# A change to a kernel

A Trainium2 kernel in raw Bass. Each change is traced through the code before it is run; then its result is given, and at the end why.

## The inputs

From the reference program:

~~~python
D_MODEL = 2048
BATCH = 1
SEQ = 256
DEPTH = 1
CTX_LEN = 256
GRID_W = 64
ATTN_HEADS = 8
ATTN_HEAD_DIM = 64
ATTN_VALUE_DIM = 2 * ATTN_HEAD_DIM
ATTN_WIDTH = ATTN_HEADS * ATTN_VALUE_DIM
QK_WIDTH = 2 * ATTN_HEADS * ATTN_HEAD_DIM
ROPE_THETA = 10000.0
Q_BLOCK = 128
POOL_WINDOWS = (2, 4, 8, 16)
POOL_GROUPS = len(POOL_WINDOWS)
POOL_WIDTH = D_MODEL // 2
POOL_GROUP_DIM = POOL_WIDTH // POOL_GROUPS
N_BRANCHES = 2
D_FF = 4 * D_MODEL
EPS = 1e-6
Q_OFF = 0
K_OFF = Q_OFF + QK_WIDTH
V_OFF = K_OFF + QK_WIDTH
P_OFF = V_OFF + ATTN_WIDTH
G_OFF = P_OFF + POOL_WIDTH
IN_WIDTH = G_OFF + N_BRANCHES * D_MODEL
DEPTH_2 = 2
N_MIXERS = 3
HEAD_DIM = 64
ROPE_DIM = HEAD_DIM // 4
ROPE_THETA_2 = 500000.0
NORM_EPS = 1e-5
A_HEADS = D_MODEL // HEAD_DIM
A_KV_HEADS = A_HEADS // 8
A_GROUP = A_HEADS // A_KV_HEADS
A_WIDTH = A_HEADS * HEAD_DIM
A_KV_WIDTH = A_KV_HEADS * HEAD_DIM
A_IN = 2 * A_WIDTH + 2 * A_KV_WIDTH
A_WINDOW = 128
A_QBLOCK = 128
B_HEADS = D_MODEL // HEAD_DIM
def setup_inputs(seed=0):
    out = dict(first_inputs(seed))
    for name, value in second_inputs(seed + 1).items():
        if name != "x":
            out[name + "_2"] = value
    return out
def setup_inputs(seed=0):
    import zlib
    import numpy as np
    out = dict(_drawn_inputs(seed))
    spreads = {}
    factors = {'q_norm_w': 4.414,
     'k_norm_w': 3.638,
     'lambda_q1': 8.0,
     'lambda_q2': 3.935,
     'norm_w_2': 8.0,
     'final_norm_w_2': 2.784,
     'a_sinks_2': 8.0,
     'b_cmp_k_pos_2': 8.0,
     'b_cmp_k_w1_2': 3.632,
     'b_cmp_k_w2_2': 3.637,
     'b_cmp_v_pos_2': 6.603}
    for name, (base, spread) in spreads.items():
        noise = np.random.default_rng([zlib.crc32(name.encode()), seed]).standard_normal(out[name].shape)
        drawn = base * np.exp(spread * noise) if base else spread * noise
        out[name] = __import__('jax').numpy.asarray(drawn.astype(out[name].dtype))
    for name, factor in factors.items():
        out[name] = (out[name] * factor).astype(out[name].dtype)
    return out
~~~

## The kernel

This version passes the check below. Parts that the changes do not touch are left out, as marked.

~~~python
from contextlib import ExitStack
import concourse.bass as bass
import concourse.mybir as mybir
import numpy as np
F32, F32R, I32 = mybir.dt.float32, mybir.dt.float32r, mybir.dt.int32
ACT = mybir.ActivationFunctionType
ALU = mybir.AluOpType
AX = mybir.AxisListType
P = 128
D = 2048
KT = D // P
NW = 512
UK = 4
L = 256
T = L // P
HEADS1, VD = 8, 128
W1 = 1024
EPS1, EPS2 = 1e-6, 1e-5
LAM_INIT = 0.8 - 0.6
HD = 64
KVG = 4
# ... lines 22 to 29 left out
UNIT, GROUP = {}, {}
UNITS = _g = 0
for _name, _nu, _ng in PHASES:
    UNIT[_name], GROUP[_name] = UNITS, _g
# ... lines 34 to 53 stand in the diff
for _e in range(4):
    for _i in CONDITIONS_MLP:
        LOADED_BEHIND[UNIT["mlp"] + 16 * _e + _i] += ["sum"]
LOADS = CONDITIONS_FIRST * ["mod"]
for _u in range(UNITS):
# ... lines 59 to 64 left out
BUILD = {}
_b = 0
# ... lines 67 to 73 stand in the diff
OUT_ORDER = [(0, 0), (0, 1), (0, 2), (1, 0), (1, 1), (1, 2), (0, 3), (1, 3)] + [(n, k) for n in (2, 3) for k in range(4)]
OUT_DONE = {6: 0, 7: 1, 11: 2, 15: 3}
# ... lines 76 to 82 stand in the diff
         12: ("turn", "b_ks"), 13: ("norm", 1), 14: ("turn", "b_kw"), 15: ("turn", "b_q2")}
def plus(base, step, i):
    return base if i is None else base + step * i
def dit_kernel(nc, a, out):
    ctx = ExitStack()
    sb = lambda n, s, d=F32: ctx.enter_context(nc.sbuf_tensor(n, s, d))
    sem = lambda n: ctx.enter_context(nc.semaphore(n))
    v3 = lambda ap, n: ap.rearrange("p (t n) -> p t n", n=n)
    raw = sb("raw", [P, 4, UK, NW])
    whi = sb("whi", [P, 2, UK, NW], F32R)
    wlo = sb("wlo", [P, 2, UK, NW], F32R)
    xhi = sb("xhi", [P, KT, L], F32R)
    xlo = sb("xlo", [P, KT, L], F32R)
    with nc.sbuf_tensor("hhi", [P, 8, L], F32R) as hhi, nc.sbuf_tensor("hlo", [P, 8, L], F32R) as hlo:
        pass
    qkv = sb("qkv", [P, 10240])
    with nc.sbuf_tensor("front", [P, 8192], F32), nc.sbuf_tensor("ghi", [P, KT, L], F32R) as ghi, \
            nc.sbuf_tensor("glo", [P, KT, L], F32R) as glo:
        pass
    with nc.sbuf_tensor("front2", [P, 12288], F32), nc.sbuf_tensor("chi", [P, 4, L], F32R) as chi, \
            nc.sbuf_tensor("clo", [P, 4, L], F32R) as clo:
        pass
    arena = sb("arena", [P, 16384])
    res, rows, big = arena[:, 0:4096], arena[:, 4096:8192], arena[:, 8192:16384]
    res3, rows3 = v3(res, D), v3(rows, D)
    ident = sb("ident", [P, P])
    cols1 = sb("cols1", [P, P])
    cols2 = sb("cols2", [P, V_END])
    modcol = sb("modcol", [P, 64])
# ... lines 112 to 116 left out
    mean, rstd, neghalf = sb("mean", [P, 12]), sb("rstd", [P, 12]), sb("neghalf", [P, 12])
    lam = sb("lam", [P, 8])
    m8, s8 = sb("m8", [P, 2, 8]), sb("s8", [P, 2, 8])
# ... lines 120 to 124 left out
    vec1, vec2 = big[:, 2048:2176], big[:, 2176:2304]
    lamv = v3(big[:, 2304:2560], HD)
    qkw = v3(big[:, 2560:2688], HD)
    qkws = v3(big[:, 2688:2816], HD)
    rcos, rsin = v3(big[:, 2816:3200], HD), v3(big[:, 3200:3584], HD)
    posf, ang, angk, invf = (v3(big[:, 3584 + 16 * n:3600 + 16 * n], ROT) for n in range(4))
# ... lines 131 to 136 stand in the diff
    front_out = {("q", 0): qk6[:, 0:2], ("k", 0): qk6[:, 2:4], ("k", 1): qk6[:, 4:6], ("v", 0): v1[:, 0:2], ("v", 1): v1[:, 2:4],
                 ("u", 0): u_rows}
    gates = v3(big, 2 * D)
# ... lines 140 to 142 left out
    band = rows[:, 2048:4096].rearrange("p (s g n) -> p s g n", s=2, g=4)
    poolw = big[:, 6144:8192].rearrange("p (g c n) -> p g c n", g=4, c=2)
    cosw, sinw = v3(tab[:, 0:384], HD), v3(tab[:, 384:768], HD)
# ... lines 146 to 155 stand in the diff
    cond_sum, ones = qkv[:, 4096:6144], sel[:, 0:P]
    mix_tile = lambda kt: 2 * (kt // 4) + kt % 2 + 8 * (kt % 4 // 2)
# ... lines 158 to 204 left out
    acc = ctx.enter_context(nc.psum_tensor("acc", [P, 4, NW], F32))
    turn = ctx.enter_context(nc.psum_tensor("turn", [P, 2, NW], F32))
    aux = ctx.enter_context(nc.psum_tensor("aux", [P, 2, NW], F32))
# ... lines 208 to 210 left out
    hi_ready, lo_ready = sem("hi_ready"), sem("lo_ready")
    units_used, cond_used, shared_done = sem("units_used"), sem("cond_used"), sem("shared_done")
    acc_freed = sem("acc_freed")
    turned = sem("turned")
    hi_rounded, xt_ready = sem("hi_rounded"), sem("xt_ready")
    act_chain, dve_chain = sem("act_chain"), sem("dve_chain")
    params_in, setup_turned, cols_ready = sem("params_in"), sem("setup_turned"), sem("cols_ready")
    silu_exp, modw_ready = sem("silu_exp"), sem("modw_ready")
    sumsq_ready, mean_ready, rstd_ready = sem("sumsq_ready"), sem("mean_ready"), sem("rstd_ready")
# ... lines 220 to 225 stand in the diff
    slab_ready, slab_turned, slabT_ready = sem("slab_ready"), sem("slab_turned"), sem("slabT_ready")
    scores1, max1, exp1, attn1 = sem("scores1"), sem("max1"), sem("exp1"), sem("attn1")
    attn_turned, attnT_ready, head_out, head_done = sem("attn_turned"), sem("attnT_ready"), sem("head_out"), sem("head_done")
    head_sq = sem("head_sq")
    cond_summed, norm_columns, norm_taken = sem("cond_summed"), sem("norm_columns"), sem("norm_taken")
    y_done, y_ready, head_turned, headT_ready, up_hi, up_ready = (sem(n) for n in (
        "y_done", "y_ready", "head_turned", "headT_ready", "up_hi", "up_ready"))
    first_rows_done, first_rows_added = sem("first_rows_done"), sem("first_rows_added")
    x_in = [sem(f"x_in{n}") for n in range(4)]
# ... lines 235 to 252 left out
        b, rows = FRONT_PRODUCTS[p % 12]
# ... lines 254 to 256 left out
        (quarter, n) = divmod(p, 12)
        b, rows = FRONT_PRODUCTS[n]
        if FRONT[b][0] in "kv" and rows == 0:
# ... lines 260 to 279 left out
    def _(sp):
        count = {"load": 0, "plain": 0, "mod": 0, "sum": 0}
        def load(kind, src, narrow=False):
# ... lines 283 to 303 left out
        def load_unit(src, narrow=False):
# ... lines 305 to 313 left out
                for k in range(4):
                    load_unit(w[k * 512:(k + 1) * 512, c0 + j * NW:c0 + (j + 1) * NW])
# ... lines 316 to 327 stand in the diff
        for j in range(4):
            for k in range(4):
# ... lines 330 to 351 left out
        for t, half, through, n in ((0, 0, final_act, 1), (0, 1, final_act, 2), (1, 0, final_dve, 1), (1, 1, final_act, 3)):
            cols = slice(half * W1, (half + 1) * W1)
            sp.wait_ge(through, n)
            sp.dma_start(out[t * P:(t + 1) * P, cols], rows3[:, t, cols]).then_inc(out_sent, 16)
        sp.wait_ge(out_sent, 64)
# ... lines 357 to 365 stand in the diff
            (vec2[V_NORM_A:V_POOL, :], a["norm_w"].rearrange("l (r n) -> (l r) n", n=P)),
            (vec2[V_POOL:V_SUBLN, :], a["pool_scale"].rearrange("(r n) -> r n", n=P)),
# ... lines 368 to 382 stand in the diff
            pool.tensor_tensor(rstd_o, mean_o, neghalf[:, 0:1], ALU.pow).then_inc(rstd_ready, 1)
        def root(n, width, i=None, per=0, first=0):
# ... lines 385 to 391 stand in the diff
        pool.dma_start(poolw, a["pool_w"].rearrange("g (c p) n -> p g c n", p=P)).then_inc(pool_in, 16)
        root(RMS["att1"], 12)
# ... lines 394 to 402 left out
        for n in range(4):
            cols = slice(n * NW, (n + 1) * NW)
# ... lines 405 to 414 left out
        at = ATTN["a"]
# ... lines 416 to 442 left out
    def _(act):
# ... lines 444 to 446 left out
        def split_halves(first, n, i=None, per=0, loads=0):
            loads = loads or per
            for k, half in ((h // 2, h % 2) for h in range(first, first + n)):
                if k < UNITS:
                    n = LOAD_OF_UNIT[k]
                    if half == 0:
                        act.wait_ge(raw_in[n % 4], plus(16 * (n // 4 + 1), 4 * loads, i))
                    if k >= 2:
                        act.wait_ge(units_used, plus(2 * k - 3 + half, 2 * per, i))
                    on = slice(half * UK // 2, (half + 1) * UK // 2)
                    act.activation(whi[:, k % 2, on], raw[:, n % 4, on], ACT.Copy).then_inc(hi_ready, 1)
        def split(u, n, i=None, per=0, loads=0):
            split_halves(2 * u, 2 * n, i, per, loads)
        def group_done(last, i=None, per=0):
# ... lines 461 to 463 left out
        def build(g, k, dst, scale=None, shift=None, i=None, per=0):
            bank = turn[:, g % 2, :]
# ... lines 466 to 473 left out
            else:
                if g % 8 >= 2:
                    act.wait_ge(xt_ready, g - 1)
                for n in range(2):
                    ins = act.activation(mtmp[:, g % 2, n * L:(n + 1) * L], bank[:, n * L:(n + 1) * L],
# ... lines 479 to 497 stand in the diff
            act.activation(modrow1, aux[:, 0, :], ACT.Copy).then_inc(modrow_ready, 1)
        def front_build(n):
            quarter, rows, pair = n // 4, n // 2 % 2, n % 2
            scale, shift = ((scale_x, shift_x), (scale_ctx, shift_ctx))[rows]
            dst = (xhi[:, 4 * quarter + 2 * pair:4 * quarter + 2 * pair + 2, :], chi[:, 2 * pair:2 * pair + 2, :])[rows]
            act.wait_ge(turned, n + 1)
            act.wait_ge(cond_ready, quarter + 1)
            if n >= 2:
                act.wait_ge(xt_ready, n - 1)
            if rows:
                act.wait_ge(units_used, 16 * quarter)
            for c in range(2):
                kt = 4 * quarter + 2 * pair + c
                ins = act.activation(mtmp[:, n % 2, c * L:(c + 1) * L], turn[:, n % 2, c * L:(c + 1) * L], ACT.Identity,
                                     scale=scale[:, kt:kt + 1], bias=shift[:, kt:kt + 1])
            link(ins)
            act.activation(dst.rearrange("p k n -> p (k n)"), mtmp[:, n % 2, :], ACT.Copy).then_inc(hi_rounded, 1)
        def take_product(p):
            front_done(act, p)
# ... lines 517 to 528 stand in the diff
                products = [12 * quarter + p for p, (c, _) in enumerate(FRONT_PRODUCTS) if c == b]
                if quarter == 0 and len(products) == 2:
                    take_product(products[0])
# ... lines 532 to 542 stand in the diff
                if quarter == 1 and b == 0:
                    act.wait_ge(lam_sum, 1)
                    act.activation(lam[:, 2:4], lam[:, 0:2], ACT.Exp).then_inc(lam_done, 1)
# ... lines 546 to 548 left out
                if quarter == 3 and b in (3, 4):
                    for n in range(2 * (b - 3), 2 * (b - 3) + 2):
                        act.wait_ge(pooled, n + 1)
                        act.activation(dT[:, 2 * n:2 * n + 2, :].rearrange("p k n -> p (k n)"), turn[:, n % 2, :], ACT.Copy)\
                           .then_inc(pooled_copied, 1)
        u0, g0 = UNIT["att"], GROUP["att"]
# ... lines 555 to 571 left out
        for h in range(HEADS1):
            act.wait_ge(slab_turned, 1 + (h + 1))
            act.activation(slabT, aux_flat[:, 0:768], ACT.Copy).then_inc(slabT_ready, 1)
            def exponentials(t):
                act.wait_ge(max1, plus(t + 1, T, h))
# ... lines 577 to 580 left out
            def copy_probs(t):
                act.wait_ge(attn_turned, plus(t + 1, T, h))
# ... lines 583 to 589 stand in the diff
                copy_pool(h)
# ... lines 591 to 612 left out
        u0 = UNIT["up"]
# ... lines 614 to 644 left out
        u0 = 2 * UNIT["mlp"]
# ... lines 646 to 658 left out
        def quarter(e, u0, b0, loads=16):
# ... lines 660 to 702 left out
        u0 = UNIT["a_in"]
# ... lines 704 to 781 left out
        u0, g0 = UNIT["b_att"], GROUP["b_att"]
# ... lines 783 to 850 left out
    def _(dve):
# ... lines 852 to 854 left out
        def split_halves(first, n, i=None, per=0):
            for k, half in ((h // 2, h % 2) for h in range(first, first + n)):
                if k < UNITS:
                    on = slice(half * UK // 2, (half + 1) * UK // 2)
                    dve.wait_ge(hi_ready, plus(2 * k + 1 + half, 2 * per, i))
                    dve.tensor_tensor(wlo[:, k % 2, on], raw[:, LOAD_OF_UNIT[k] % 4, on], whi[:, k % 2, on].bitcast(F32), ALU.subtract)\
                       .then_inc(lo_ready, 1)
        def split(u, n, i=None, per=0):
            split_halves(2 * u, 2 * n, i, per)
        def group_done(last, i=None, per=0):
# ... lines 865 to 867 left out
        def build(g, k, hi, lo, scale=None, shift=False, i=None, per=0):
# ... lines 869 to 880 left out
        def left_operand_of_conditions():
            sc = silu_c[:, :, :].rearrange("p c k -> p k c")
            dve.memset(cflat[:, 2 * KT:], 0.0).then_inc(modw_ready, 1)
            dve.tensor_copy(cvec, sc).then_inc(modw_ready, 1)
        def mean_of_blocks(t, sums, eps):
            dve.wait_ge(sumsq_ready, sums)
            link(dve.tensor_reduce(mean[:, t:t + 1], sq_part[:, t:t + 1], AX.X, ALU.add))
# ... lines 888 to 899 stand in the diff
            at = (0 if shift else 32) + 8 * quarter
            dve.wait_ge(modcol_ready, 1 + m + 1)
            dve.tensor_copy(modcol[:, at:at + 8], aux[:, 1, 0:8]).then_inc(modcol_taken, 1)
            if shift:
                k0, k1 = 4 * quarter, 4 * quarter + 4
                dve.wait_ge(modcol_taken, 1 + m + 1)
                dve.wait_ge(cols_ready, 2)
                for c, (sc, sh) in enumerate(((scale_x, shift_x), (scale_ctx, shift_ctx))):
                    link(dve.tensor_tensor(sc[:, k0:k1], mc[:, c, 16 + k0:16 + k1], cols1[:, 16 + k0:16 + k1], ALU.add))
                    link(dve.scalar_tensor_tensor(sc[:, k0:k1], sc[:, k0:k1], 1.0, cols2[:, V_NORM1 + k0:V_NORM1 + k1], ALU.add,
                                                  ALU.mult))
                    ins = dve.tensor_tensor(sh[:, k0:k1], mc[:, c, k0:k1], cols1[:, k0:k1], ALU.add)
                ins.then_inc(cond_ready, 1)
        def front_build(n):
            to = 2 * (n % 2) + (0 if n // 2 % 2 else 4 * (n // 4))
            hi, lo = (chi, clo) if n // 2 % 2 else (xhi, xlo)
            dve.wait_ge(hi_rounded, n + 1)
            flat = lambda x: x[:, to:to + 2, :].rearrange("p k n -> p (k n)")
            dve.tensor_tensor(flat(lo), mtmp[:, n % 2, :], flat(hi).bitcast(F32), ALU.subtract).then_inc(xt_ready, 1)
# ... lines 919 to 957 left out
        def prepare(h, i, root):
            src = qk6[:, :, bass.ds(h * P, P)]
            dve.wait_ge(rstd_ready, root)
            link(dve.tensor_tensor(pairs_of(slab), pairs_of(src),
                                   bc(rstd[:, 0:12].rearrange("p (s c) -> p s c", c=2).unsqueeze(3), [P, 6, 2, HD]), ALU.mult), i)
            sw = sinw.rearrange("p s (f two d) -> p s f two d", f=2, two=2)
            for c in range(2):
                for two in range(2):
                    ins = dve.tensor_tensor(halves(slab2)[:, :, c, :, two, :], halves(slab)[:, :, c, :, 1 - two, :],
                                            sw[:, :, :, two, :], ALU.mult)
            link(ins, i)
            link(dve.tensor_tensor(pairs_of(slab), pairs_of(slab), bc(cosw.unsqueeze(2), [P, 6, 2, HD]), ALU.mult), i)
            dve.tensor_tensor(slab, slab, slab2, ALU.add).then_inc(slab_ready, 1)
# ... lines 971 to 986 left out
        norm_summed = 0
        def sum_for_norm(count):
            for c in range(norm_summed, norm_summed + count):
                if c >= 8 and c % 4 == 0:
                    dve.wait_ge(norm_columns, c // 4 - 1)
                sum_rows(norm_sums[c // 4], SUM["norm"] + c, c % 4, range(UK))
            return norm_summed + count
        take_front_condition(0)
        take_front_condition(1)
        front_build(0)
# ... lines 997 to 1020 stand in the diff
                    dve.wait_ge(lam_done, 1)
                    link(dve.tensor_tensor(lam[:, 4:5], lam[:, 2:3], lam[:, 3:4], ALU.subtract))
                    link(dve.tensor_scalar(lam[:, 5:6], lam[:, 4:5], LAM_INIT, None, ALU.add))
# ... lines 1024 to 1043 stand in the diff
                dve.scalar_tensor_tensor(prob[:, 0, :], prob[:, 0, :], s8[:, 0, 0:1], prob[:, 1, :], ALU.mult, ALU.subtract)\
                   .then_inc(attn1, 1)
            def output(t):
                root = RMS["att1"] + (2 if last else 3) + t
                dve.wait_ge(head_sq, 1 + (plus(t + 1, T, h)))
                link(dve.tensor_tensor_reduce(out=osq, in0=orow[:, t, :], in1=orow[:, t, :], scale=1.0, scalar=0.0, op0=ALU.mult,
                                              op1=ALU.add, accum_out=mean_o), i)
                dve.tensor_scalar(mean_o, mean_o, 1.0 / VD, EPS1, ALU.mult, ALU.add).then_inc(mean_ready, 1)
                dve.wait_ge(rstd_ready, plus(root, 3, h))
                ins = dve.tensor_scalar(orow[:, t, :], orow[:, t, :], rstd_o, 1.0 - LAM_INIT, ALU.mult, ALU.mult)
                if t == 0:
# ... lines 1055 to 1073 stand in the diff
            output(1)
        with dve.Fori(0, HEADS1 - 1) as h:
# ... lines 1076 to 1081 left out
        dve.wait_ge(norm_taken, 1)
# ... lines 1083 to 1186 left out
        def quarter(e, u0, g0, b0, s0, last=False, conditions=False):
# ... lines 1188 to 1336 left out
                dve.tensor_copy(at["probT"][q % 2][:, 512:512 + 2 * keys], turn[:, 1, 0:2 * keys]).then_inc(probsT_ready[1], 1)
# ... lines 1338 to 1473 left out
        cols = slice(3 * NW, 4 * NW)
# ... lines 1475 to 1486 left out
        dve.wait_ge(rstd_ready, RMS["final"] + 2)
        dve.tensor_scalar(rows3[:, 1, 0:W1], rows3[:, 1, 0:W1], rstd[:, 1:2], None, ALU.mult).then_inc(final_dve, 1)
    @block.tensor
    def _(pe):
        for signal, n in ((modcol_ready, 1), (slab_turned, 1)):
            pe.sem_inc(signal, n)
        def multiply(u, k, k_units, bank0, k_first=0, hi=xhi, lo=xlo, i=None, per=0, tiles=range(UK), used=True, tile=lambda kt: kt,
# ... lines 1494 to 1509 stand in the diff
        def last_units(u, bank0, hi, lo, tile=lambda kt: kt, between=None):
            for t in range(T):
# ... lines 1512 to 1517 left out
        def product(u0, g, k_units, k_first=0, hi=xhi, lo=xlo, built=None, i=None, per=0, g_count=0, g_per=0):
# ... lines 1519 to 1524 left out
        def condition(c, k, bank):
            n = LOAD_OF_COND[c]
            pe.wait_ge(raw_in[n % 4], 16 * (n // 4 + 1))
            for kk in range(UK):
                kt = UK * k + kk
# ... lines 1530 to 1536 left out
        def front_columns(m):
            pe.wait_ge(modrow_ready, m + 1)
            pe.wait_ge(modcol_taken, 1 + m)
# ... lines 1540 to 1550 stand in the diff
            quarter, src, pair = n // 4, (res3, rows3)[n // 2 % 2], n % 2
            if n >= 2:
                pe.wait_ge(xt_ready, n - 1)
            for k in range(2):
                for t in range(T):
                    kt = 4 * quarter + 2 * pair + k
                    mm = pe.transpose(turn[:, n % 2, k * L + t * P:k * L + (t + 1) * P], src[:, t, kt * P:(kt + 1) * P], ident[:, :])
            mm.then_inc(turned, 1)
        def turn_rows(name, src, pairs=range(8), i=None, per=0, ready=None):
# ... lines 1560 to 1572 left out
        def first_group(name, build, src, hi=xhi, lo=xlo, ready=None):
# ... lines 1574 to 1582 left out
        def turned_groups(name, count, build, src):
            first_group(name, build, src)
            product(UNIT[name] + 4, GROUP[name] + 1, 4, built=built(build), g_count=GROUP[name] + 1)
            groups(name, count // 2 - 1, first=2, build=build)
        def groups(name, turns, first=0, build=None):
            with pe.Fori(0, turns) as i:
# ... lines 1589 to 1610 stand in the diff
                pe.wait_ge(acc_freed, p - 1)
            for part in range(2):
                pe.wait_ge(xt_ready, 4 * quarter + 2 * rows + part + 1)
                hi, lo, k_first = (chi, clo, 0) if rows else (xhi, xlo, 4 * quarter)
# ... lines 1615 to 1632 stand in the diff
                pe.wait_ge(pool_in, 16)
# ... lines 1634 to 1646 left out
        u0, g0 = UNIT["att"], GROUP["att"]
# ... lines 1648 to 1665 left out
        for h in range(HEADS1):
# ... lines 1667 to 1676 left out
            def turn_probs(t):
                pe.wait_ge(attn1, plus(t + 1, T, h))
                for k in range(4):
                    mm = pe.transpose(aux[:, 0, k * P:(k + 1) * P], prob[:, 0, k * P:(k + 1) * P], ident[:, :])
                mm.then_inc(attn_turned, 1)
            def output(t):
                pe.wait_ge(attnT_ready, plus(t + 1, T, h))
                pe.wait_ge(head_sq, 1 + plus(t, T, h))
# ... lines 1685 to 1697 stand in the diff
            fill(0)
            pe.wait_ge(slabT_ready, h + 1)
            scores(0)
            if h < 4:
# ... lines 1702 to 1707 stand in the diff
            fill(2)
# ... lines 1709 to 1713 left out
        u0, g0 = UNIT["up"], GROUP["up"]
        def sum_rows(b):
            pe.wait_ge(cond_summed, SUM["gates"] + (4 * b + 4 if b < 4 else 32))
            pe.wait_ge(modcol_taken, 1 + CONDITIONS1 + (b if b < 4 else b - 1))
            total, bank = (gate_sum[b % 2], 1) if b < 4 else (cond_sum[:, (b - 4) * NW:(b - 3) * NW], b % 2)
# ... lines 1719 to 1735 left out
        u0, g0 = UNIT["wo"], GROUP["wo"]
# ... lines 1737 to 1753 left out
        u0, g0 = UNIT["mlp"], GROUP["mlp"]
# ... lines 1755 to 1780 left out
        def quarter(e, u0, g0, b0, s0, first=False, last=False):
# ... lines 1782 to 1831 left out
        u0, g0 = UNIT["a_in"], GROUP["a_in"]
        for g in range(5):
            pe.wait_ge(acc_freed, g0 + g - 1)
            for k in range(4):
# ... lines 1836 to 1838 left out
                if g == 0 and k == 0:
                    turn_rows("a", res3, (6, 7), ready=lambda g: pe.wait_ge(res_done, 4))
# ... lines 1841 to 1844 left out
                    turn_queries("a", g - 2)
# ... lines 1846 to 1861 stand in the diff
            n, k = OUT_ORDER[i]
            multiply(UNIT[name] + i, k, 4, 2 * ((GROUP[name] + n) % 2), 0, ghi, glo, tiles=tiles)
        def attention(name):
# ... lines 1865 to 1867 left out
            def fill(half):
                u, part = divmod(half, 2)
# ... lines 1870 to 1988 left out
        through = lambda g: pe.wait_ge(acc_freed, GROUP["a_out"] + g // 2 + 1)
# ... lines 1990 to 1993 left out
        u0, g1 = UNIT["b_att"], GROUP["b_att"]
# ... lines 1995 to 2006 left out
        for kt in range(KT):
# ... lines 2008 to 2082 left out
    tok = np.arange(L)
# ... lines 2084 to 2131 left out
~~~

## The check

Each version is built for the chip and then run in the instruction-level simulator with its race detector on. The run must end, and the outputs must be finite and agree with the reference within bounds. A version can fail by a data race, a semaphore race, a deadlock, NaN or inf, wrong values, a read of memory that it has not written, or a refusal by the build. The simulator fills memory that was never written with NaN and refuses most reads of bytes that still belong to an earlier tile.

## Change 1, to the kernel above

~~~diff
--- before.py
+++ after.py
@@ -34,20 +34,20 @@
     UNITS, _g = UNITS + _nu, _g + _ng
 FRONT = [("u", 0), ("u", 1), ("k", 0), ("k", 1), ("q", 0), ("q", 1), ("v", 0), ("v", 1)]
 FRONT_COLS = {"q": 0, "k": W1, "v": 2 * W1, "u": 3 * W1}
-FRONT_CONDITIONS = (1, 1, 2, 2, 2, 0, 0, 0)
+FRONT_CONDITIONS = ((0, 1, 2, 1, 2, 2, 1, 1), (1, 1, 1, 1, 1, 1, 1, 1), (1, 1, 1, 1, 1, 1, 0, 0))
+CONDITION_DONE, COLUMNS_AT = (3, 1, 1), (4, 2, 2)
+FRONT_SUMS = ((0, 0, 1, 1, 0, 0, 2, 2), (0, 0, 2, 2, 0, 0, 2, 2), (0, 0, 2, 2, 0, 0, 2, 2), (1, 1, 2, 2, 1, 1, 2, 0))
 FRONT_PRODUCTS = [(b, rows) for b, (name, _) in enumerate(FRONT) for rows in range(2 if name in "kv" else 1)]
 CONDITIONS1 = 8
 CONDITIONS_FIRST = 8
-CONDITIONS_AT = [n for _ in range(3) for n in FRONT_CONDITIONS]
+CONDITIONS_AT = [n for quarter in FRONT_CONDITIONS for n in quarter]
 SUM = {"norm": 0, "gates": 32, "mlp": 48}
-SUMS_BEFORE = 3 * [(0, 0, 1, 1, 1, 1, 1, 1)] + [(1, 1, 1, 1, 1, 1, 0, 0)]
-SUMS_AFTER = 3 * [(0, 0, 0, 0, 0, 0, 1, 1)] + [(0, 0, 1, 1, 0, 0, 0, 0)]
-SUM_COLUMNS = {(1, 0): 1, (2, 0): 3, (3, 0): 5, (0, 6): 0, (1, 6): 2, (2, 6): 4, (3, 4): 6, (3, 7): 7}
+SUM_COLUMNS = {(0, 7): 0, (1, 3): 1, (1, 7): 2, (2, 3): 3, (2, 7): 4, (3, 2): 5, (3, 4): 6, (3, 7): 7}
 CONDITIONS_UP, CONDITIONS_WO, CONDITIONS_MLP = (1, 3, 5, 7, 9, 11, 13, 15), (2, 3, 5, 6, 7, 9, 10, 11), (4, 6, 11, 13)
 LOADED_BEHIND = {u: [] for u in range(UNITS)}
 for _u in range(32):
-    LOADED_BEHIND[_u + 2] += SUMS_AFTER[_u // 8][_u % 8] * ["sum"] + (CONDITIONS_AT[_u] if _u < 24 else 0) * ["mod"]
-    LOADED_BEHIND[_u + 2] += (SUMS_BEFORE[(_u + 1) // 8][(_u + 1) % 8] if _u < 31 else 0) * ["sum"]
+    LOADED_BEHIND[_u + 2] += (CONDITIONS_AT[_u] if _u < 24 else 0) * ["mod"]
+    LOADED_BEHIND[_u + 2] += (FRONT_SUMS[(_u + 1) // 8][(_u + 1) % 8] if _u < 31 else 0) * ["sum"]
 for _name, _at in (("up", CONDITIONS_UP), ("wo", CONDITIONS_WO)):
     for _i in _at:
         LOADED_BEHIND[UNIT[_name] + _i] += ["sum"]
@@ -67,7 +67,7 @@
 for _name, _nb in BUILDS:
     BUILD[_name] = _b
     _b += _nb
-RMS = {"rows": 0, "att1": 1, "mlp": 25, "a": 27, "b": 28, "final": 29}
+RMS = {"rows": 0, "ctx": 1, "att1": 2, "mlp": 26, "a": 28, "b": 29, "final": 30}
 ATTN = {"a": {"slots": 2, "halves": 2, "slot0": 0, "round0": 0, "group0": 0, "z": "a_z", "out": "a_out"},
         "b": {"slots": 4, "halves": 1, "slot0": 16, "round0": 8, "group0": KVG, "z": "b_z", "out": "b_out"}}
 ROUNDS = 8
@@ -76,7 +76,7 @@
 NEXT_ROWS = {9: (0, 1), 10: (2, 3), 13: (4, 5)}
 FLAT = {n: i for i, n in enumerate(("a_k", "a_q0", "a_q1", "a_q2", "a_q3", "b_kc", "b_vc", "b_q0", "b_q1", "b_ks", "b_kw",
                                     "b_q2", "b_q3"))}
-SMALL = 19
+SMALL, SMALL_FIRST = 11, 8
 V_NORM1, V_NORM2, V_NORM_A, V_NORM_B, V_POOL, V_SUBLN, V_KPOS, V_VPOS, V_END = 0, 16, 32, 48, 64, 72, 73, 89, 105
 STEPS = {0: ("turn", "b_kc"), 2: ("hidden", 0), 4: ("turn_hidden", 0), 5: ("out", 0), 6: ("turn", "b_vc"),
          7: ("turn", "b_q0"), 8: ("hidden", 1), 9: ("turn", "b_q1"), 10: ("turn_hidden", 1), 11: ("out", 1),
@@ -131,6 +131,7 @@
     scale_ctx, shift_ctx = big[:, 3648:3664], big[:, 3664:3680]
     junk = big[:, 4096:6144]
     norm_sums = [res[:, 0:NW], rows[:, 0:NW]] + 3 * [res[:, 0:NW], res[:, NW:2 * NW]]
+    c_rows = big[0:32, 3744:3872]
     qk6 = v3(qkv[:, 0:6144], W1)
     v1 = v3(qkv[:, 6144:10240], W1)
     u_rows = v3(big[:, 6144:8192], W1)
@@ -146,10 +147,10 @@
     heads = v3(res[:, 0:2048], L)
     prob = v3(rows[:, 0:1024], NW)
     probT = rows[:, 1792:2304]
-    slab2 = v3(rows[:, 0:768], P)
+    slab2 = v3(rows[:, 3072:3840], P)
     slab = v3(rows[:, 1024:1792], P)
     slabT = rows[:, 2304:3072]
-    orow, osq = v3(rows[:, 3840:4096], VD), rows[:, 3200:3328]
+    orow, osq = v3(rows[:, 3840:4096], VD), sb("osq", [P, VD])[:, :]
     upa, upb = v3(res[:, 0:1024], NW), v3(res[:, 1024:2048], NW)
     yacc = v3(big[:, 0:4096], D)
     gated_out = v3(qkv[:, 0:1024], NW)
@@ -220,6 +221,7 @@
     normed = sem("normed")
     modcol_ready, modcol_taken = sem("modcol_ready"), sem("modcol_taken")
     modrow_ready, bias_in, c_in, rows_in = sem("modrow_ready"), sem("bias_in"), sem("c_in"), sem("rows_in")
+    ctx_in, first_params_in, b_mod_in = sem("ctx_in"), sem("first_params_in"), sem("b_mod_in")
     cond_ready, lam_done, sin_arg, sin_done = sem("cond_ready"), sem("lam_done"), sem("sin_arg"), sem("sin_done")
     lam_sum, half_set = sem("lam_sum"), sem("half_set")
     pool_in, pooled, pooled_copied = sem("pool_in"), sem("pooled"), sem("pooled_copied")
@@ -316,12 +318,16 @@
         def output_blocks(w):
             for n, k in OUT_ORDER:
                 load_unit(w[k * 512:(k + 1) * 512, n * NW:(n + 1) * NW])
-        for _ in range(CONDITIONS_FIRST):
+        for c in range(CONDITIONS_FIRST):
             load_condition()
+            if c == 3:
+                sp.dma_start(res3, a["x"].rearrange("(t p) n -> p t n", p=P)).then_inc(rows_in, 16)
         for quarter in range(4):
-            for name, j in FRONT:
+            for b, (name, j) in enumerate(FRONT):
                 c0 = FRONT_COLS[name] + j * NW
                 load_unit(a["w_in"][quarter * 512:(quarter + 1) * 512, c0:c0 + NW])
+                if (quarter, b) == (0, 1):
+                    sp.dma_start(rows3, a["ctx"].rearrange("(t p) n -> p t n", p=P)).then_inc(ctx_in, 16)
         for h in range(HEADS1):
             for k in range(4):
                 load_unit(a["w_in"][k * 512:(k + 1) * 512, 2 * D + h * NW:2 * D + (h + 1) * NW])
@@ -357,9 +363,7 @@
     @block.gpsimd
     def _(pool):
         pool.memset(neghalf[:, :], -0.5).then_inc(half_set, 1)
-        pool.dma_start(res3, a["x"].rearrange("(t p) n -> p t n", p=P)).then_inc(rows_in, 16)
-        pool.dma_start(rows3, a["ctx"].rearrange("(t p) n -> p t n", p=P)).then_inc(rows_in, 16)
-        small = [
+        first = [
             (sel[:, :], a["c_sel"]),
             (vec2[V_NORM1:V_NORM2, :], a["norm_attn_w"].rearrange("(r n) -> r n", n=P)),
             (vec2[V_NORM2:V_NORM_A, :], a["norm_mlp_w"].rearrange("(r n) -> r n", n=P)),
@@ -368,15 +372,16 @@
             (vec2[V_SUBLN:V_KPOS, :], a["subln_w"].rearrange("(r n) -> r n", n=P)),
             (vec2[V_KPOS:V_VPOS, :], a["kpos"].rearrange("(l two) d -> l (two d)", two=2)),
             (vec2[V_VPOS:V_END, :], a["vpos"].rearrange("(l two) d -> l (two d)", two=2)),
+        ]
+        small = [
             (qkw[:, 0, :], a["q_norm_w"].partition_broadcast(P)), (qkw[:, 1, :], a["k_norm_w"].partition_broadcast(P)),
             (rcos, a["c_cos"]), (rsin, a["c_sin"]), (invf[:, 0, :], a["c_invf"]),
             (pos2[:, :], a["positions"].rearrange("(t p) -> p t", p=P)),
             (sinks[:, :], a["sinks"].partition_broadcast(P)),
         ] + [(lamv[:, n, :], a[f"lam{n}"].partition_broadcast(P)) for n in range(4)]
-        assert len(small) == SMALL
-        for dst, src in small:
-            slow = {"allow_slow_non_contiguous": True} if dst.dtype == I32 else {}
-            pool.dma_start(dst, src, **slow).then_inc(params_in, 16)
+        assert (len(first), len(small)) == (SMALL_FIRST, SMALL)
+        for dst, src in first:
+            pool.dma_start(dst, src).then_inc(first_params_in, 16)
         pool.wait_ge(half_set, 1)
         def root_of_output(n, i=None):
             pool.wait_ge(mean_ready, plus(n + 1, 3, i))
@@ -385,7 +390,12 @@
             pool.wait_ge(mean_ready, plus(n + 1, per, i))
             at = slice(first, first + width)
             pool.tensor_tensor(rstd[:, at], mean[:, at], neghalf[:, 0:width], ALU.pow).then_inc(rstd_ready, 1)
-        root(RMS["rows"], 4)
+        root(RMS["rows"], 2)
+        pool.wait_ge(turned, 2)
+        for dst, src in small:
+            slow = {"allow_slow_non_contiguous": True} if dst.dtype == I32 else {}
+            pool.dma_start(dst, src, **slow).then_inc(params_in, 16)
+        root(RMS["ctx"], 2, first=2)
         pool.wait_ge(turned, BUILD["mix"])
         pool.dma_start(band, a["c_band"]).then_inc(pool_in, 16)
         pool.wait_ge(pooled, 4)
@@ -479,19 +489,23 @@
                                          ACT.Identity, scale=scale(k + n), bias=shift(k + n))
                 link(ins)
                 act.activation(out2, mtmp[:, g % 2, :], ACT.Copy).then_inc(hi_rounded, 1)
+        act.dma_start(c_rows[0:16], a["c"].rearrange("(r n) -> r n", n=P)).then_inc(c_in, 16)
+        act.dma_start(c_rows[16:32], a["c_ctx"].rearrange("(r n) -> r n", n=P)).then_inc(c_in, 16)
         act.dma_start(ident[:, :], a["c_ident"]).then_inc(c_in, 16)
-        act.dma_start(vec1[96:112, :], a["c"].rearrange("(r n) -> r n", n=P)).then_inc(c_in, 16)
-        act.dma_start(vec1[112:128, :], a["c_ctx"].rearrange("(r n) -> r n", n=P)).then_inc(c_in, 16)
-        act.dma_start(vec1[0:96, :], a["b_mod"].rearrange("(r n) -> r n", n=P)).then_inc(c_in, 16)
+        act.dma_start(vec1[0:96, :], a["b_mod"].rearrange("(r n) -> r n", n=P)).then_inc(b_mod_in, 16)
+        act.wait_ge(half_set, 1)
+        act.activation(m8[:, 0, :], neghalf[:, 0:8], ACT.Silu)
         act.wait_ge(setup_turned, 1)
-        act.activation(cols1[:, :], aux[:, 0, 0:P], ACT.Copy).then_inc(cols_ready, 1)
+        act.activation(cols1[:, 96:128], aux[:, 0, 0:32], ACT.Copy).then_inc(cols_ready, 1)
         act.wait_ge(cols_ready, 1)
         act.activation(silu_c[:, :, :].rearrange("p c k -> p (c k)"), cols1[:, 96:128], ACT.Silu).then_inc(silu_exp, 1)
-        act.wait_ge(rows_in, 32)
-        for i in range(4):
+        def first_squares(i):
             if i > 0:
                 act.wait_ge(sumsq_ready, i)
             act.activation(junk, arena[:, i * D:(i + 1) * D], ACT.Square, accum_out=lam[:, 4 + i:5 + i]).then_inc(sumsq_ready, 1)
+        act.wait_ge(rows_in, 16)
+        for i in range(T):
+            first_squares(i)
         def copy_front_condition(m):
             act.wait_ge(cond_used, 4 * m + 4)
             act.wait_ge(modcol_ready, 1 + m)
@@ -517,12 +531,16 @@
             act.activation(front_destination(p), banks(p), ACT.Copy).then_inc(acc_freed, 1)
         copy_front_condition(0)
         act.wait_ge(setup_turned, 2)
-        act.activation(cols2[:, :], turn[:, 0, 0:V_END], ACT.Copy).then_inc(cols_ready, 1)
+        act.activation(cols1[:, 0:96], turn[:, 0, 0:96], ACT.Copy)
+        act.activation(cols2[:, :], turn[:, 0, P:P + V_END], ACT.Copy).then_inc(cols_ready, 1)
         copy_front_condition(1)
         front_build(0)
         split_halves(0, 1)
         front_build(1)
         split_halves(1, 3)
+        act.wait_ge(ctx_in, 16)
+        for i in range(T, 2 * T):
+            first_squares(i)
         for quarter in range(4):
             for b in range(8):
                 u = 8 * quarter + b
@@ -532,11 +550,12 @@
                 split(u + 2, 1)
                 if quarter == 0:
                     take_product(products[-1])
-                if b < 2:
-                    front_build(4 * quarter + 2 + b)
+                if b == 1:
+                    for n in range(2):
+                        front_build(4 * quarter + 2 + n)
                 if quarter < 3:
-                    if b in (2, 4):
-                        copy_front_condition(2 * (quarter + 1) + (b == 4))
+                    if b in (CONDITION_DONE[quarter], 5):
+                        copy_front_condition(2 * (quarter + 1) + (b == 5))
                     if b == 6:
                         for n in range(2):
                             front_build(4 * (quarter + 1) + n)
@@ -583,7 +602,7 @@
                 act.activation(probT, aux[:, 0, :], ACT.Copy).then_inc(attnT_ready, 1)
             def copy_output(t):
                 act.wait_ge(head_out, plus(t + 1, T, h))
-                act.activation(orow[:, t, :], aux[:, 1, 0:VD], ACT.Copy).then_inc(head_sq, 1)
+                act.activation(orow[:, t, :], aux[:, 1, t * 2 * VD:t * 2 * VD + VD], ACT.Copy).then_inc(head_sq, 1)
             split(u0 + 2, 1, h, 4)
             exponentials(0)
             if h < 4:
@@ -888,12 +907,16 @@
             dve.tensor_scalar(mean[:, t:t + 1], mean[:, t:t + 1], 1.0 / D, eps, ALU.mult, ALU.add).then_inc(mean_ready, 1)
         dve.wait_ge(silu_exp, 1)
         left_operand_of_conditions()
-        dve.wait_ge(sumsq_ready, 4)
-        dve.tensor_scalar(mean[:, 0:4], lam[:, 4:8], 1.0 / D, EPS1, ALU.mult, ALU.add).then_inc(mean_ready, 1)
-        dve.wait_ge(rstd_ready, 1)
-        for i in range(4):
-            part = arena[:, i * D:(i + 1) * D]
-            dve.tensor_scalar(part, part, rstd[:, i:i + 1], None, ALU.mult).then_inc(normed, 1)
+        def first_mean(t0):
+            dve.wait_ge(sumsq_ready, t0 + T)
+            dve.tensor_scalar(mean[:, t0:t0 + T], lam[:, 4 + t0:4 + t0 + T], 1.0 / D, EPS1, ALU.mult, ALU.add).then_inc(mean_ready, 1)
+        def first_norm(t0):
+            dve.wait_ge(rstd_ready, t0 // T + 1)
+            for i in range(t0, t0 + T):
+                part = arena[:, i * D:(i + 1) * D]
+                dve.tensor_scalar(part, part, rstd[:, i:i + 1], None, ALU.mult).then_inc(normed, 1)
+        first_mean(0)
+        first_norm(0)
         mc = modcol[:, :].rearrange("p (s c) -> p c s", c=2)
         def take_front_condition(m):
             quarter, shift = divmod(m, 2)
@@ -997,24 +1020,31 @@
         split_halves(0, 1)
         front_build(1)
         split_halves(1, 3)
+        first_mean(T)
         for quarter in range(4):
             for b in range(8):
                 products = [12 * quarter + p for p, (c, _) in enumerate(FRONT_PRODUCTS) if c == b]
-                norm_summed = sum_for_norm(SUMS_BEFORE[quarter][b])
+                sums = FRONT_SUMS[quarter][b]
+                norm_summed = sum_for_norm(min(sums, 1))
                 if quarter and len(products) == 2:
                     add_product(products[0])
+                if quarter < 3 and b in (COLUMNS_AT[quarter] + 1, 6):
+                    take_front_condition(2 * (quarter + 1) + (b == 6))
+                if (quarter, b) == (3, 7):
+                    dve.wait_ge(pooled, 4)
+                    prepare(0, None, RMS["att1"] + 1)
+                norm_summed = sum_for_norm(max(sums - 1, 0))
                 split(8 * quarter + b + 2, 1)
-                norm_summed = sum_for_norm(SUMS_AFTER[quarter][b])
+                if (quarter, b) == (0, 0):
+                    first_norm(T)
                 if quarter:
                     add_product(products[-1])
-                if b < 2:
-                    front_build(4 * quarter + 2 + b)
-                if quarter < 3:
-                    if b in (3, 5):
-                        take_front_condition(2 * (quarter + 1) + (b == 5))
-                    if b == 6:
-                        for n in range(2):
-                            front_build(4 * (quarter + 1) + n)
+                if b == 1:
+                    for n in range(2):
+                        front_build(4 * quarter + 2 + n)
+                if quarter < 3 and b == 6:
+                    for n in range(2):
+                        front_build(4 * (quarter + 1) + n)
                 if quarter == 0 and b == 4:
                     tables()
                 if quarter == 1 and b == 1:
@@ -1024,20 +1054,19 @@
                 if quarter == 3 and b == 5:
                     dve.wait_ge(acc_freed, 12 * quarter + 8)
                     mean_squares(0, None)
-                if quarter == 3 and b == 6:
-                    prepare(0, None, RMS["att1"] + 1)
         dve.wait_ge(norm_columns, 8)
-        dve.tensor_copy(modcol[:, :], aux[:, 1, 8:72]).then_inc(norm_taken, 1)
+        dve.tensor_copy(modcol[:, :], aux[:, 1, 448:512]).then_inc(norm_taken, 1)
         u0 = UNIT["att"]
         def low_up(g):
             dve.wait_ge(up_hi, g + 1)
             src = dT[:, 2 * g:2 * g + 2, :] if g < 4 else heads[:, 2 * g - 8:2 * g - 6, :]
             dve.tensor_tensor(xlo[:, 2 * g:2 * g + 2, :], src, xhi[:, 2 * g:2 * g + 2, :].bitcast(F32), ALU.subtract).then_inc(up_ready, 1)
         def head(h, i, last=False):
-            def probabilities(t):
+            def maximum(t):
                 dve.wait_ge(scores1, plus(t + 1, T, h))
                 link(dve.tensor_reduce(lam[:, 0:2], turn[:, :, :], AX.X, ALU.max), i)
                 dve.tensor_scalar(lam[:, 0:2], lam[:, 0:2], -(HD ** -0.5), None, ALU.mult).then_inc(max1, 1)
+            def probabilities(t):
                 dve.wait_ge(exp1, 1 + (plus(t + 1, T, h)))
                 link(dve.reciprocal(s8[:, 0, 0:2], lam[:, 2:4]), i)
                 link(dve.tensor_scalar(prob[:, 1, :], prob[:, 1, :], s8[:, 0, 1:2], lam[:, 5:6], ALU.mult, ALU.mult), i)
@@ -1055,19 +1084,21 @@
                     link(ins, i)
                 else:
                     ins.then_inc(head_done, 1)
-            split(u0 + 2, 1, h, 4)
-            probabilities(0)
-            split(u0 + 3, 1, h, 4)
             if not last:
                 dve.wait_ge(slab_turned, 1 + plus(1, 1, h))
                 mean_squares(h + 1, i)
+            split(u0 + 2, 1, h, 4)
+            maximum(0)
+            probabilities(0)
+            split_halves(2 * (u0 + 3), 1, h, 4)
+            if not last:
+                prepare(h + 1, i, plus(RMS["att1"] + 2, 3, h))
+            maximum(1)
+            split_halves(2 * (u0 + 3) + 1, 1, h, 4)
             probabilities(1)
             split(u0 + 4, 1, h, 4)
             output(0)
-            dve.wait_ge(attn_turned, plus(2, T, h))
-            if not last:
-                prepare(h + 1, i, plus(RMS["att1"] + 2, 3, h))
-            else:
+            if last:
                 for g in range(4):
                     low_up(g)
             split(u0 + 5, 1, h, 4)
@@ -1494,16 +1525,16 @@
                      rows=range(T)):
             for kk in tiles:
                 if kk % 2 == 0:
-                    pe.wait_ge(lo_ready, plus(2 * u + 1 + kk // 2, 2 * per, i))
+                    pe.wait_ge(hi_ready, plus(2 * u + 1 + kk // 2, 2 * per, i))
                 kt = k_first + UK * k + kk
                 w_hi, w_lo = whi[:, u % 2, kk], wlo[:, u % 2, kk]
-                for t in rows:
-                    bank = acc[:, bank0 + t, :]
-                    tok = slice(t * P, (t + 1) * P)
-                    pe.matmul(bank, hi[:, tile(kt), tok], w_hi, start=kt == k_first, stop=False, skip_group_check=True)
-                    pe.matmul(bank, hi[:, tile(kt), tok], w_lo, start=False, stop=False, skip_group_check=True)
-                    mm = pe.matmul(bank, lo[:, tile(kt), tok], w_hi, start=False, stop=kt == k_first + UK * k_units - 1,
-                                   skip_group_check=True)
+                for x, w in ((hi, w_hi), (lo, w_hi), (hi, w_lo)):
+                    if w is w_lo and kk % 2 == 0:
+                        pe.wait_ge(lo_ready, plus(2 * u + 1 + kk // 2, 2 * per, i))
+                    for t in rows:
+                        mm = pe.matmul(acc[:, bank0 + t, :], x[:, tile(kt), t * P:(t + 1) * P], w,
+                                       start=kt == k_first and x is hi and w is w_hi,
+                                       stop=kt == k_first + UK * k_units - 1 and w is w_lo, skip_group_check=True)
                 if kk % 2 == 1 and used:
                     mm.then_inc(units_used, 1)
             return mm
@@ -1540,11 +1571,11 @@
             for s in range(4):
                 mm = pe.matmul(aux[:, 1, 2 * s:2 * s + 2], modrow1[:, s * P:(s + 1) * P], sel[:, P:P + 2], start=True, stop=True)
             mm.then_inc(modcol_ready, 1)
-        def norm_column(g):
+        def norm_column(g, columns):
             pe.wait_ge(cond_summed, 4 * g + 4)
-            pe.wait_ge(modcol_taken, 1 + min(2 * (g // 2) + 4, CONDITIONS1))
+            pe.wait_ge(modcol_taken, 1 + columns)
             for s in range(4):
-                at = 8 + 8 * g + 2 * s
+                at = 448 + 8 * g + 2 * s
                 mm = pe.matmul(aux[:, 1, at:at + 2], norm_sums[g][:, s * P:(s + 1) * P], sel[:, 0:2], start=True, stop=True)
             mm.then_inc(norm_columns, 1)
         def front_rows(n):
@@ -1589,22 +1620,24 @@
                 for n in range(2):
                     product(UNIT[name] + 4 * (first + n), GROUP[name] + first + n, 4, built=built(build), i=i, per=8,
                             g_count=GROUP[name] + first + n, g_per=2)
-        pe.wait_ge(c_in, 64)
-        pe.transpose(aux[:, 0, 0:P], vec1, ident[:, :]).then_inc(setup_turned, 1)
+        pe.wait_ge(c_in, 48)
+        pe.transpose(aux[:, 0, 0:32], c_rows, ident[0:32, 0:32]).then_inc(setup_turned, 1)
         pe.wait_ge(modw_ready, 2)
         for c in range(4):
             front_condition(c)
-        pe.wait_ge(params_in, 16 * SMALL)
+        pe.wait_ge(first_params_in, 16 * SMALL_FIRST)
+        pe.wait_ge(b_mod_in, 16)
+        pe.transpose(turn[:, 0, 0:96], vec1[0:96, :], ident[0:96, 0:96])
+        pe.transpose(turn[:, 0, P:P + V_END], vec2[0:V_END, :], ident[0:V_END, 0:V_END]).then_inc(setup_turned, 1)
         front_columns(0)
-        pe.transpose(turn[:, 0, 0:V_END], vec2[0:V_END, :], ident[0:V_END, 0:V_END]).then_inc(setup_turned, 1)
         for c in range(4):
             front_condition(4 + c)
-        pe.wait_ge(normed, 4)
+        pe.wait_ge(normed, T)
         pe.wait_ge(cols_ready, 2)
         front_rows(0)
         front_rows(1)
         front_columns(1)
-        next_condition = 8
+        next_condition, columns = 8, 2
         for p, (quarter, (b, rows)) in enumerate((q, x) for q in range(4) for x in FRONT_PRODUCTS):
             shared, u = FRONT[b][0] in "kv", 8 * quarter + b
             if p >= 2:
@@ -1615,18 +1648,23 @@
                 mm = multiply(u, 0, 1, 2 * (p % 2), k_first, hi, lo, tiles=(2 * part, 2 * part + 1), used=rows == shared)
             if shared and rows == 0:
                 mm.then_inc(shared_done, 1)
-            if b < 2:
-                front_rows(4 * quarter + 2 + b)
+            if b == 1:
+                if quarter == 0:
+                    pe.wait_ge(normed, 2 * T)
+                for n in range(2):
+                    front_rows(4 * quarter + 2 + n)
             if rows == 0 and (quarter, b) in SUM_COLUMNS:
-                norm_column(SUM_COLUMNS[quarter, b])
+                norm_column(SUM_COLUMNS[quarter, b], columns)
             if quarter < 3:
                 if (b, rows) == (6, 0):
+                    front_columns(2 * (quarter + 1) + 1)
                     front_rows(4 * (quarter + 1))
                     front_rows(4 * (quarter + 1) + 1)
                 if rows == shared:
-                    if b in (3, 5):
-                        front_columns(2 * (quarter + 1) + (b == 5))
-                    for _ in range(FRONT_CONDITIONS[b]):
+                    if b == COLUMNS_AT[quarter]:
+                        front_columns(2 * (quarter + 1))
+                    columns = 2 * (quarter + 1) + (b >= COLUMNS_AT[quarter]) + (b >= 6)
+                    for _ in range(FRONT_CONDITIONS[quarter][b]):
                         front_condition(next_condition)
                         next_condition += 1
             elif rows == shared and b in (3, 4):
@@ -1685,13 +1723,10 @@
                 if h and t == 0:
                     pe.wait_ge(headT_ready, h)
                 for k in range(4):
-                    mm = pe.matmul(aux[:, 1, 0:VD], probT[:, k * P:(k + 1) * P], v1[:, k, h * VD:(h + 1) * VD],
+                    mm = pe.matmul(aux[:, 1, t * 2 * VD:t * 2 * VD + VD], probT[:, k * P:(k + 1) * P], v1[:, k, h * VD:(h + 1) * VD],
                                    start=k == 0, stop=k == 3)
                 mm.then_inc(head_out, 1)
             pe.wait_ge(slab_ready, h + 1)
-            if h == 0:
-                pe.wait_ge(norm_taken, 1)
-            pe.wait_ge(head_sq, 1 + (2 * h))
             for s in range(6):
                 mm = pe.transpose(aux_flat[:, s * P:(s + 1) * P], slab[:, s, :], ident[:, :])
             mm.then_inc(slab_turned, 1)
@@ -1702,6 +1737,8 @@
                 pool_product(h)
             fill(1)
             turn_probs(0)
+            if h == 1:
+                pe.wait_ge(norm_taken, 1)
             if h:
                 turn_head(h - 1)
             scores(1)
@@ -1846,16 +1883,16 @@
         def multiply_gate(u, k, tiles):
             for kk in tiles:
                 if kk % 2 == 0:
-                    pe.wait_ge(lo_ready, 2 * u + 1 + kk // 2)
+                    pe.wait_ge(hi_ready, 2 * u + 1 + kk // 2)
                 kt = UK * k + kk
-                for c in range(4):
-                    bank = acc[:, 2 + c // 2, c % 2 * L:(c % 2 + 1) * L]
-                    cols = slice(c * P, (c + 1) * P)
-                    pe.matmul(bank, whi[:, u % 2, kk, cols], xhi[:, kt, :], start=kt == 0 and c % 2 == 0, stop=False,
-                              skip_group_check=True)
-                    pe.matmul(bank, wlo[:, u % 2, kk, cols], xhi[:, kt, :], start=False, stop=False, skip_group_check=True)
-                    mm = pe.matmul(bank, whi[:, u % 2, kk, cols], xlo[:, kt, :], start=False, stop=kt == KT - 1,
-                                   skip_group_check=True)
+                w_hi, w_lo = whi[:, u % 2, kk], wlo[:, u % 2, kk]
+                for w, x in ((w_hi, xhi), (w_hi, xlo), (w_lo, xhi)):
+                    if w is w_lo and kk % 2 == 0:
+                        pe.wait_ge(lo_ready, 2 * u + 1 + kk // 2)
+                    for c in range(4):
+                        mm = pe.matmul(acc[:, 2 + c // 2, c % 2 * L:(c % 2 + 1) * L], w[:, c * P:(c + 1) * P], x[:, kt, :],
+                                       start=kt == 0 and c % 2 == 0 and w is w_hi and x is xhi,
+                                       stop=kt == KT - 1 and w is w_lo, skip_group_check=True)
                 if kk % 2 == 1:
                     mm.then_inc(units_used, 1)
         def multiply_out(name, i, tiles=range(UK)):
~~~

### Trace

1. Hunks in order.
 - Schedule tables: `FRONT_CONDITIONS` per quarter, `FRONT_SUMS`, `SUM_COLUMNS`, `LOADED_BEHIND`.
 - `RMS` gains "ctx", shifting later entries. `SMALL` 19 becomes 11 + 8.
 - `c_rows` in `big`; `slab2` moves to rows[3072:3840]; `osq` becomes its own tensor.
 - Three new semaphores. x and ctx now load from the sync queue.
 - Pool splits its parameter loads and the first roots.
 - ACT, DVE and PE handle x and ctx separately. Setup transposes are split.
 - `copy_output` and `output` use aux[:, 1, t*256 : t*256+128]. Norm columns move to aux[:, 1, 448:512].
 - `maximum` and `prepare` are reordered within a head.
 - `multiply` and `multiply_gate` wait on `hi_ready`, then `lo_ready`, and reorder the matmuls.
 - PE drops the `norm_taken` and `head_sq` waits before the slab transposes, and adds a `norm_taken` wait at h == 1.

2. Parameter counts. `first` holds sel, norm1, norm2, norm_w, pool_scale, subln, kpos and vpos: 8. `small` holds 7 + 4 = 11. PE waits 16*8 on `first_params_in` before `vec2` or `sel` is read. Who waits for `small` on the DVE side is left out.

3. Setup. c, c_ctx and ident give `c_in` 48. PE transposes `c_rows` [32,128] into aux[:, 0, 0:32], and ACT copies it to cols1[:, 96:128]. Condition matmuls overwrite aux bank 0 only after `modw_ready` 2, which follows the silu and that copy. `vec1[0:96]` goes to turn cols 0:96 and `vec2` to 128:233. ACT copies both, and its second copy raises `cols_ready` to 2, which `front_rows(0)` awaits. Sound.

4. Does the late ctx path deadlock? Load 8 (unit 0) needs condition 4 consumed, which needs `front_columns(0)` and so ACT past `rows_in` 16; x was queued after condition 3. ctx follows unit 1. ACT then does squares 2 and 3, DVE's `first_mean(T)` makes `mean_ready` 2, and Pool, past `turned` 2, makes `rstd_ready` 2. DVE normalizes at (0,0), and PE waits `normed` 4 at (0,1). No cycle. `junk` is written before `front_build(2)` writes anything.

5. Conditions. Quarter 0 issues 8; 9,10; 11; 12,13; 14,15; 16; 17 at b=1..7. m=2 ends at b=3, with columns at b=4 before condition 12. m=3 ends at b=5, with columns at (6,0) before 16. Quarter 1: 18 and 19 end m=4 at b=1, columns at b=2; 20..23 end m=5 at b=5. Quarter 2: 26, 27 end m=6; 28..31 end m=7. Total 32, matching `CONDITION_DONE` and `COLUMNS_AT`.

6. Sums. Quarters end after c5, c13, c21 and c31; total 32. c8 at DVE (1,3) needs `norm_columns` 1, made at PE (0,7). c12 at (1,7) needs 2, made at (1,3), whose input c7 was summed at (1,2). c16 at (2,3) needs 3 from (1,7). c20 at (2,7) needs 4 from (2,3). c24 at (3,2) needs 5 from (2,7). c28 at (3,4) needs 6 from (3,2). Column 7 at (3,7) follows c31 at (3,6). Each wait is met.

7. `norm_column` waits `modcol_taken` 1 + columns. At (0,7) columns = 4, and DVE has taken m=3 at b=6. At (1,3) columns = 5, and DVE takes m=4 at (1,3) after adding the rows-0 product, which PE signals before the column. At (2,3) columns = 7, likewise. Notably this wait keeps PE out of aux bank 1 while DVE reads cols 0:8, although the columns are disjoint.

8. `multiply`. For kk=0 the order is hi*w_hi (start), lo*w_hi, then hi*w_lo after `lo_ready`; stop falls on w_lo. `units_used` rises after the w_lo matmuls of odd kk, so both halves of `whi` and `wlo` stay protected. `multiply_gate` starts only on c even, with the first w_hi*xhi, for two groups in a bank. The numbers hold.

9. Roots. Pool's order is rows (1), ctx (2), att1 (3); `prepare(0)` awaits att1+1 = 3. In the head loop `mean_ready` stays in the order next head, output 0, output 1. `prepare(h+1)` overwrites `slab` after `slab_turned` 1+h+1. `slab2` at 3072:3840 no longer meets `prob` (0:1024), and the band under it is finished through `pooled` 4.

10. Now the removed PE waits. `pe.wait_ge(slab_ready, h + 1)` is followed at once by six transposes into `aux_flat[:, 0:768]`: bank 0 whole and bank 1 cols 0:256. Who else is on aux bank 1? At h=0, DVE's `dve.tensor_copy(modcol[:, :], aux[:, 1, 448:512])` waits `norm_columns` 8, raised at PE (3,7,0). `slab_ready` 1 comes from `prepare(0)` at DVE (3,7), earlier than that copy on the DVE queue. DVE goes on to add products and then copy, while PE, after its last product, may transpose. PE awaits `norm_taken` only at h == 1. Nothing printed orders PE's writes of bank 1 against this read.

11. Does column separation close it? Columns 0:256 and 448:512 are disjoint, so values survive. But the Trainium skill's PSUM page says that two engines on one bank and quadrant collide even at disjoint columns, with wrong reads. The same bank and all four quadrants are involved. Not closed.

12. The same for h ≥ 1. ACT's `copy_output(1)` reads aux[:, 1, 256:384]; formerly `head_sq` ≥ 1+2h held PE until then. Now `prepare(h+1)` precedes `output(0)` on DVE, so `slab_ready` h+1 no longer implies that the previous copy finished. The remaining `head_sq` wait stands in `output(t)`, later than the transposes. For h=1, PE can write bank 1 while ACT reads head 0's second output. Lines 1709 to 1713 are left out, but the first case in step 10 does not need them.

13. SBUF: `osq` adds 512 bytes; the total cannot be formed because allocations are left out.

14. Weighing: schedules, counts and numerics hold where printed. The unordered PE writes and DVE/ACT reads on aux bank 1 are the fault found, first at head 0's slab transposes against the `norm_taken` copy. The forecast is a PSUM bank conflict reported as a data race. The remaining doubt is whether the detector judges by bank or by bytes, since the bytes are disjoint.

Verdict before the run: it fails with a data race (chance of passing: 40 in 100).

### Result

The version failed with a data race.

~~~text
PsumBankConflict: PSUM bank conflict (core 0): DVE READ(aux) and the earlier PE WRITE(aux) both use PSUM bank 7, partitions 0-31, and nothing orders them: the earlier instruction is PE instruction #1433 and engine DVE is only synchronized with PE instructions through #1427.
Prior Instruction I-9303 :  PE Matmult out=[dt.float32@aux_set+640:[[1024, 128], [1, 128]]] in=[dt.float32@ident_set:[[128, 128], [1, 128]], dt.float32@arena_set+5760:[[16384, 128], [1, 128]]] start_tensor_calc=True stop_tensor_calc=True is_transpose=True tile_size=(128, 128) tile_position=(0, 0)  update:S[slab_turned]++1
Current Instruction I-4565 : DVE TensorCopy wait:S[norm_columns]>=8 out=[dt.float32@modcol_set:[[64, 128], [1, 64]]] in=[dt.float32@aux_set+960:[[1024, 128], [1, 64]]]  update:S[norm_taken]++1
~~~

## Trying a fix

Step 10 found it: PE #1433, the sixth slab transpose (aux+640), against DVE's modcol copy from aux+960, both bank 7, DVE synchronized only through #1427. The dropped `norm_taken` wait must return at h == 0. Step 12's slip needs `head_sq` back against ACT's `copy_output(1)`.

~~~diff
--- before.py
+++ after.py
@@ -1728,4 +1728,7 @@
                 mm.then_inc(head_out, 1)
             pe.wait_ge(slab_ready, h + 1)
+            if h == 0:
+                pe.wait_ge(norm_taken, 1)
+            pe.wait_ge(head_sq, 1 + 2 * h)
             for s in range(6):
                 mm = pe.transpose(aux_flat[:, s * P:(s + 1) * P], slab[:, s, :], ident[:, :])
~~~

The copy's `norm_columns` 8 and last products precede these transposes on PE, so the `norm_taken` wait closes no cycle. `head_sq` 1 + 2 * h counts both output copies of the previous head, and neither needs the next slab. The counts are those of the passing version. What remains is a fault hidden behind the first, likely in left-out lines of the reordered head loop or in the values. Chance of passing: 84 in 100.

The patched version passed the check.

The run confirms that the bank conflict is gone; the patched version was not run on a chip. The restored `norm_taken` wait cures the fault by ordering the slab transposes after DVE's read. The `head_sq` wait was not tested alone, so its need rests on the code. The patch restores both PE waits that the change had dropped in front of the slab transposes, and so gives up the overlap of a head's slab transposes with ACT's previous output copy. The wait under `if h == 1:` is now redundant.

## Why change 1 failed

The rule that decides the case is on the Trainium skill's PSUM page: two engines on one bank and quadrant conflict even at disjoint columns. Before the change, `if h == 0: pe.wait_ge(norm_taken, 1)` stood in front of the transposes, and `slab_ready` could not replace it, because DVE raises it before the copy. A run on the chip would be harmed if the two overlap: that page measures `PSUM_COLLISION` and wrong data for colliding reads.

The trace in hindsight. The trace's forecast of a PSUM bank conflict was right. Steps 10 and 11 decided it and hold. One reason in step 12 is wrong: `slab_ready` did not imply the second output copy before the change either, because `prepare(h + 1)` already preceded `output(1)` on DVE. Only the removed `head_sq` wait ordered that copy, as the step also says. The result settles the doubt in step 14: the detector judged by bank, with columns 128:256 against 448:512. Step 12's second fault, `copy_output(1)` reading `aux[:, 1, 256:384]` against the next head's transposes, is likely but was never shown by a run, since the failing run reported the conflict at head 0; unseen lines bear on it. The patched version closes it with the `head_sq` wait. Steps 3 and 4 rest partly on left-out lines, the condition matmuls and the load waits.

To carry over. When a change removes or delays a wait before an engine's read or write of PSUM, list every other engine's read and write of that bank and quadrant and find what orders each; disjoint columns in one bank and quadrant do not make them safe.
